# A change to a kernel

A Trainium2 kernel in raw Bass. Each change is traced through the code before it is run; then its result is given, and at the end why.

## The inputs

From the reference program:

~~~python
D_MODEL = 1024
BATCH = 1
SEQ = 512
DEPTH = 2
HEAD_DIM = 64
Q_BLOCK = 128
ROPE_THETA = 10000.0
NORM_EPS = 1e-6
A_HEADS = 8
A_KV_HEADS = 2
IDX_HEADS = 4
IDX_DIM = 64
DSA_TOPK = 256
B_HEADS = 8
B_KV_HEADS = 2
SWA_WINDOW = 128
C_HEADS = 8
C_KV_HEADS = 2
CMP_STRIDE = 16
CMP_LEN = 2 * CMP_STRIDE
CMP_HIDDEN = 128
SLC_BLOCK = 64
SLC_TOPN = 16
NSA_WINDOW = 512
D_HEADS = 8
Q_LORA = 256
KV_LORA = 128
NOPE_DIM = 64
ROPE_DIM = 32
V_DIM = 64
N_EVEN = (DEPTH + 1) // 2
N_ODD = DEPTH // 2
AB_SPLITS = (A_HEADS * HEAD_DIM, A_KV_HEADS * HEAD_DIM, A_KV_HEADS * HEAD_DIM, IDX_HEADS * IDX_DIM, IDX_DIM, IDX_HEADS, A_HEADS * HEAD_DIM, B_HEADS * HEAD_DIM, B_KV_HEADS * HEAD_DIM, B_KV_HEADS * HEAD_DIM, B_HEADS * HEAD_DIM)
AB_COLS = sum(AB_SPLITS)
AB_WIDTH = (A_HEADS + B_HEADS) * HEAD_DIM
CD_SPLITS = (C_HEADS * HEAD_DIM,) + (C_KV_HEADS * HEAD_DIM,) * 6 + (C_HEADS * 3, C_HEADS * HEAD_DIM, Q_LORA, KV_LORA, ROPE_DIM, D_HEADS * V_DIM)
DEPTH_2 = 4
N_MOD = 6
def setup_inputs(seed=0):
    out = dict(first_inputs(seed))
    for name, value in second_inputs(seed + 1).items():
        if name != "x":
            out[name + "_2"] = value
    return out
def setup_inputs(seed=0):
    import zlib
    import numpy as np
    out = dict(_drawn_inputs(seed))
    spreads = {}
    factors = {}
    for name, (base, spread) in spreads.items():
        noise = np.random.default_rng([zlib.crc32(name.encode()), seed]).standard_normal(out[name].shape)
        drawn = base * np.exp(spread * noise) if base else spread * noise
        out[name] = jnp.asarray(drawn.astype(out[name].dtype))
    for name, factor in factors.items():
        out[name] = (out[name] * factor).astype(out[name].dtype)
    return out
~~~

## The kernel

This version passes the check below. Parts that the changes do not touch are left out, as marked.

~~~python
from contextlib import ExitStack
import numpy as np
import concourse.bass as bass
from concourse import mybir
F32 = mybir.dt.float32
BF16 = mybir.dt.bfloat16
ALU = mybir.AluOpType
ACT = mybir.ActivationFunctionType
AX = mybir.AxisListType.X
P = 128
D = 1024
KD = D // P
S = 512
C = 256
ST = S // P
# ... lines 16 to 19 left out
RING = 3
# ... lines 21 to 52 left out
    out, at = np.zeros((n, n), np.float32), 0
# ... lines 54 to 93 left out
    pairs = np.zeros((P, P), np.float32)
# ... lines 95 to 136 left out
    def __init__(self, pairs, out, taker, op, dst, arg=None, tile=None, first=0):
        self.first = first
        self.tile = tile
        self.pairs, self.out, self.taker, self.op, self.dst, self.arg = pairs, out, taker, op, dst, arg
def build_program(nc, dram, out_dram, stages_kept=10000):
    ctx = ExitStack()
    with ctx:
        def sb(name, shape, dt=F32):
            return ctx.enter_context(nc.sbuf_tensor(name, shape, dt))
        def sem(name):
            return ctx.enter_context(nc.semaphore(name))
        ARENA = 24960
        X = sb("X", [P, KD, S])
        H = sb("H", [P, KD, S])
        CX = sb("CX", [P, KD, C])
        CH = sb("CH", [P, KD, C])
# ... lines 153 to 173 left out
        psum = ctx.enter_context(nc.psum_tensor("psum", [P, 8 * BANK], F32))
        def bank(b, n=BANK, at=0):
            return psum[:, b * BANK + at:b * BANK + at + n]
# ... lines 177 to 179 left out
        top = [0]
        def reserve(n, at=None):
            if at is not None:
                top[0] = at
            a = arena[:, top[0]:top[0] + n]
            top[0] += n
            assert top[0] <= ARENA, top[0]
            return a
# ... lines 188 to 190 left out
        weights_in = [sem(f"weights_in{i}") for i in range(RING)]
        tile_ready, act_took, dve_took = sem("tile_ready"), sem("act_took"), sem("dve_took")
        ada_summed, ada_ready, ada_taken = sem("ada_summed"), sem("ada_ready"), sem("ada_taken")
        squares_ready, mean_ready, sd_ready = sem("squares_ready"), sem("mean_ready"), sem("sd_ready")
        square_read, scaled_ready, norm_ready = sem("square_read"), sem("scaled_ready"), sem("norm_ready")
# ... lines 196 to 199 left out
        exp_done, turned = sem("exp_done"), sem("turned")
        copied = sem("copied")
        o_ready, o_taken = sem("o_ready"), sem("o_taken")
        pv_done = sem("pv_done")
        bias_in, bias_used = [sem("bias_in0"), sem("bias_in1")], sem("bias_used")
        idx_ready, relu_ready, idx_taken = sem("idx_ready"), sem("relu_ready"), sem("idx_taken")
        scratch_in, out_done = sem("scratch_in"), sem("out_done")
        q_ready, context_in = sem("q_ready"), sem("context_in")
# ... lines 208 to 213 stand in the diff
            shape = view.shape
            n = 1
            for d in shape[1:]:
                n *= d
            assert n <= SLOT, shape
            blocks.append((view, n, upper))
            return len(blocks) - 1
        def slot(b, k):
            return ring[:, b % RING, 0:blocks[b][1]].rearrange("p (k n) -> p k n", k=k)
# ... lines 223 to 225 left out
        def start_ada(layer):
            ada_left.extend((layer, j) for j in range(12))
        def next_ada():
            if not ada_left:
                return None
            layer, j = ada_left.pop(0)
            b = block(dram["ada_w"][layer, :, 512 * j:512 * j + 512].rearrange("(k p) n -> p k n", p=P))
            return b, layer, j
        def stage(kind, **kw):
            kw["kind"] = kind
            kw.setdefault("loads", [])
            stages.append(kw)
            return kw
        def wide(src, tiles_of, k=KD, cols=512, width=None, rides_from=0, **kw):
            total = width or src.shape[1]
            groups_ = []
            for c0 in range(0, total, cols):
                c1 = min(total, c0 + cols)
                b = block(src[:, c0:c1].rearrange("(k p) n -> p k n", p=P))
                groups_.append([b, (c0, c1)])
                a = next_ada() if c0 // cols >= rides_from else None
                groups_[-1].append(a)
            st = stage("project", groups=[], **kw)
            for b, (c0, c1), a in groups_:
                st["groups"].append((b, tiles_of(b, c0, c1), a))
            return st
        def t_tile(b, k, col, width, act, n, taker, op, dst, arg=None, part=0, tile=None):
            w = slot(b, k)
            return Tile([(w[:, i, col:col + width], act[:, i, 0:n]) for i in range(k)],
                        (part, width, n), taker, op, dst, arg, tile)
        def n_tile(b, k, col, width, act, tt, taker, op, dst, arg=None):
# ... lines 257 to 259 left out
        def norm(src, dst, n, gain, shift=None, sq=None):
            stage("norm", src=src, dst=dst, n=n, gain=gain, shift=shift, sq=sq)
        low_arena = arena[:, 0:KD * S].rearrange("p (t s) -> p t s", s=S)
# ... lines 263 to 265 left out
        top[0] = 0
# ... lines 267 to 277 left out
        stage("project", groups=[(b, [t_tile(b, KD, P * j, P, H, S, "act", "copy", dst)
                                      for j, dst in enumerate((QI[:, 0], QI[:, 1], KI[:, 0]))]
                                  + [n_tile(b, KD, 3 * P, 4, H, tt, "act", "scale", WI[:, tt, :], 1.0 / 16)
                                     for tt in range(ST)], None)],
              loads=[(rope_t, dram["rope_ab"]), (hn_t, dram["hn_pair"])])
# ... lines 283 to 293 left out
        def headnorm(tiles, n, consts, rows, parts, swap=None, cos=None, sin=None, wk=None):
            stage("headnorm", tiles=tiles, n=n, consts=consts, rows=rows, parts=parts, swap=swap, cos=cos, sin=sin,
                  wk=wk)
# ... lines 297 to 309 left out
        def attention(passes, wk, keys_max, loads=()):
            stage("attention", passes=passes, wk=wk, keys_max=keys_max, loads=list(loads))
        def attn_pass(q, k, v, keys, pv, dst=None, z=None, masks=None, first=True, last=True, n=S, gate=None, sink=None,
                      clamp=False, bias=None, krows=P, split=True):
# ... lines 314 to 331 left out
        top[0] = 0
# ... lines 333 to 369 left out
        for c0, c1 in ((0, 512), (512, 1024), (1024, 1536), (1536, 2048), (2048, 2488), (2488, 2744)):
# ... lines 371 to 404 left out
        top[0] = shared
# ... lines 406 to 436 left out
        wide(dram["cd_out"], lambda b, c0, c1: residual_tiles(b, c0, c1, X, H, S, None))
        while ada_left:
            stage("project", groups=[(None, [], next_ada())])
        def mod(layer, chunk, v):
# ... lines 441 to 469 stand in the diff
        prep(0, True)
        norm(X, H, S, sg(0, 0), mod(0, 0, 0), sq=low_arena)
        norm(CX, CH, C, sg(0, 1), mod(0, 0, 1))
        top[0] = 0
# ... lines 474 to 518 left out
        def at_out(b, c0, c1):
            out = []
            out += residual_tiles(b, c0, c1, X, H, S, mod(0, 2, 0))
# ... lines 522 to 528 stand in the diff
        top[0] = 0
        work = reserve(7680)
        QN = reserve(8 * S).rearrange("p (t s) -> p t s", s=S)
        KN = reserve(8 * (S + C)).rearrange("p (t s) -> p t s", s=S + C)
# ... lines 533 to 550 left out
        for t in range(8):
            passes.append(attn_pass(
                lambda g, q0, q1, t=t: QN[:, t, q0:q1], lambda g, k0, k1, t=t: KN[:, t, k0:k1],
                lambda g, kt, t=t: VN[:, kt, HD * (2 * t + g):HD * (2 * t + g) + HD],
                lambda qt: (0, 6), [(kt, 0, S) for kt in range(6)], H[:, t],
# ... lines 556 to 562 stand in the diff
        UP = S + TAPS - 1
        U = reserve(KD * UP).rearrange("p (t s) -> p t s", s=UP)
# ... lines 565 to 573 left out
        stage("conv", U=U, CV=CV, sig=SIG, taps=work[:, 0:TAPS * P].rearrange("p (t n) -> p t n", t=TAPS))
        stage("layernorm", src=CV, dst=H, sq=SIG)
        wide(dram["pw2"], lambda b, c0, c1: [
# ... lines 577 to 594 stand in the diff
                prs = []
                for tt in range(ST):
# ... lines 597 to 608 stand in the diff
        used = []
        freed_by = []
        n_tiles = n_ada = n_normed = n_squares = 0
        n_took = dict(act=0, dve=0)
        x_done = {}
        for s_, st in enumerate(stages):
# ... lines 615 to 622 left out
                for b, tiles, a in st["groups"]:
# ... lines 624 to 636 left out
            elif st["kind"] == "down":
                st["hid_done"] = hid_done
                for half, kb, b, a in st["groups"]:
# ... lines 640 to 642 left out
                    if kb == 3:
                        for m in range(4):
                            n_took["dve"] += 1
                            x_done[4 * half + m] = n_took["dve"]
                    if a:
                        n_ada += 1
                        used.append(a[0])
# ... lines 650 to 655 stand in the diff
            elif st["kind"] in ("norm", "layernorm"):
                n_normed += KD
# ... lines 658 to 666 left out
        for st in stages:
# ... lines 668 to 671 left out
        for st in stages:
# ... lines 673 to 675 left out
        def gate(eng, own, s):
# ... lines 677 to 707 left out
        landed = []
# ... lines 709 to 731 left out
        def relu_buffer(wk, qt, h):
            at = 2 * S + 4 * P * sum(t + 1 for t in range(1, qt)) + h * (qt + 1) * P
            return wk[:, at:at + (qt + 1) * P]
        @nc_block.tensor
        def _(pe):
            tiles_made = [0]
# ... lines 738 to 743 stand in the diff
                pe.wait_ge(weights_in[b % RING], landed[b])
            def modulation(a):
                layer, j = a[1], a[2]
                pe.wait_ge(ada_summed, n["ada"] + 1)
                if n["ada"] >= 1:
                    pe.wait_ge(ada_taken, n["ada"])
                vs = ada_vectors(layer, j)
                for v in range(vs):
                    for m in range(4):
                        last = nc.tensor.matmul(bank(7)[:, 2 * m + v:2 * m + v + 1], partial[:, v, P * m:P * m + P],
                                                ones[:, :], start=(v == 0 and m == 0), stop=(v == vs - 1 and m == 3),
                                                skip_group_check=True)
                last.then_inc(ada_ready, 1)
                n["ada"] += 1
            def ride(a):
                if pending:
                    modulation(pending.pop())
                if a:
                    pending.append(a)
            def project(st):
                waited = 0
                for b, tiles, a in st["groups"]:
# ... lines 766 to 786 left out
            def down(st):
                hid, hidc = st["hid"], st["hidc"]
                for half, kb, b, a in st["groups"]:
                    weights(b)
                    w = slot(b, KD)
                    for m in range(4):
# ... lines 793 to 796 left out
                        for k in range(KD):
# ... lines 798 to 800 left out
                            last = nc.tensor.matmul(bank(m), w[:, k, P * m:P * m + P], hid[:, KD * kb + k, :],
                                                    start=(kb == 0 and k == 0), stop=(kb == 3 and k == KD - 1))
                        if hidc is not None:
                            for k in range(KD):
                                last = nc.tensor.matmul(bank(4 + m // 2, C, C * (m % 2)), w[:, k, P * m:P * m + P],
                                                        hidc[:, KD * kb + k, :], start=(kb == 0 and k == 0 and m % 2 == 0),
                                                        stop=(kb == 3 and k == KD - 1), skip_group_check=True)
                        if kb == 3 or m == 3:
                            last.then_inc(tile_ready, 1)
                            tiles_made[0] += 1
                        if kb == 3:
# ... lines 812 to 817 stand in the diff
                    pe.wait_ge(norm_ready, st["norm0"])
                if st["sq"] is not None:
                    pe.wait_ge(sumsq_ready, n["sumsq"] + 1)
                    for i in range(ST):
                        last = nc.tensor.matmul(bank(6)[:, i:i + 1], st["sq"][:, 0, P * i:P * i + P], mean_d[:, 0:1],
                                                start=(i == 0), stop=(i == ST - 1), skip_group_check=True)
                    last.then_inc(mean_ready, 1)
# ... lines 825 to 829 left out
                for k in range(KD):
                    pe.wait_ge(squares_ready, n["sq"] + k + 1)
                    last = nc.tensor.matmul(bank(6, st["n"]), mean_d[:, :], st["dst"][:, k, 0:st["n"]],
# ... lines 833 to 835 left out
            def headnorm(st):
# ... lines 837 to 839 left out
                for i in range(len(normed)):
                    pe.wait_ge(squares_ready, n["sq"] + i + 1)
                    last = nc.tensor.matmul(bank(0, N)[0:rows], st["consts"](i)[0], sqb[0:parts, i % 2, 0:N],
# ... lines 843 to 958 left out
            def compress(st):
                wk = st["wk"]
                F = wk[:, 0:4 * CMP_HALF * NCMP].rearrange("p (v l n) -> p v l n", v=2, l=CMP_HALF)
# ... lines 962 to 1010 left out
            def conv(st):
# ... lines 1012 to 1020 left out
            def layernorm(st):
                for k in range(KD):
                    last = nc.tensor.matmul(bank(0), mean_d[:, :], st["src"][:, k, :], start=(k == 0), stop=(k == KD - 1))
                last.then_inc(misc_pe, 1)
                n["misc"] += 1
                for k in range(KD):
                    pe.wait_ge(squares_ready, n["sq"] + k + 1)
# ... lines 1028 to 1037 stand in the diff
                f = work_of.get(st["kind"])
                if f:
                    f(st)
                pe.sem_inc(stage_of["pe"], 1)
        @nc_block.scalar
# ... lines 1043 to 1048 stand in the diff
            def settle():
                if steps[0]:
                    act.wait_ge(act_steps, steps[0])
            def preload(function):
                step(nc.scalar.activation(unused[:, :], eps, function))
            def project(st):
# ... lines 1055 to 1058 left out
                for b, tiles, a in st["groups"]:
                    for t in tiles:
# ... lines 1061 to 1064 left out
                        part, rows, cols = t.out
                        at = (n["tile"] - 1) % PROJ_BANKS * BANK
# ... lines 1067 to 1079 left out
                        elif t.op == "relu2":
                            step(nc.scalar.activation(t.dst, src, ACT.Relu))
                            settle()
                            nc.scalar.activation(t.dst, t.dst, ACT.Square).then_inc(act_took, 1)
                        n["read"] += 1
                for dst, src in st.get("extra", []):
                    step(nc.scalar.activation(dst, src, ACT.Copy))
                if n["read"]:
# ... lines 1088 to 1093 stand in the diff
                if st["src"] is CX:
                    act.wait_ge(context_in, 16)
                for k in range(KD):
                    if st["sq"] is not None:
                        act.wait_ge(dve_took, st["x_done"][k])
                    nc.scalar.activation(into[:, k, 0:N], st["src"][:, k, 0:N], ACT.Square).then_inc(squares_ready, 1)
                n["norm"] += 1
                act.wait_ge(mean_ready, n["norm"])
                cols = N if st["sq"] is None else ST
                nc.scalar.activation(sd[:, 0:cols], bank(6, cols), ACT.Sqrt, bias=eps).then_inc(sd_ready, 1)
                n["normed"] += KD
                if st["shift"] is not None:
                    for k in range(KD):
                        act.wait_ge(scaled_ready, n["scaled"] + k + 1)
                        nc.scalar.activation(st["dst"][:, k, 0:N], st["dst"][:, k, 0:N], ACT.Identity,
                                             bias=st["shift"](k)).then_inc(norm_ready, 1)
                    act.wait_ge(norm_ready, n["normed"])
                    n["scaled"] += KD
            def headnorm(st):
# ... lines 1113 to 1210 left out
            def conv(st):
# ... lines 1212 to 1222 left out
            def layernorm(st):
# ... lines 1224 to 1227 left out
                act.wait_ge(mean_ready, n["norm"])
                nc.scalar.activation(sd[:, :], bank(1), ACT.Sqrt, bias=eps).then_inc(sd_ready, 1)
                for k in range(KD):
                    act.wait_ge(scaled_ready, n["scaled"] + k + 1)
                    nc.scalar.activation(st["dst"][:, k, :], st["dst"][:, k, :], ACT.Silu, bias=V("cv_lnb")[:, k:k + 1],
                                         scale=V("cv_lng")[:, k:k + 1]).then_inc(norm_ready, 1)
# ... lines 1234 to 1240 stand in the diff
                step(nc.scalar.activation(cond[:, :, v], V(name), ACT.Silu))
            step(nc.scalar.activation(identb[:, :], ident[:, :], ACT.Copy))
            for half in range(2):
# ... lines 1244 to 1265 left out
        def _(dve):
            steps = [0]
            n = dict(tile=0, took=0, ada=0, unit=0, pair=0, spread=0, swap=0, cos=0, sd=0, idx=0, scaled=0, rope=0, yn=0, pv=0, diag=0)
            def step(ins):
                ins.then_inc(dve_steps, 1)
                steps[0] += 1
            def settle():
                dve.wait_ge(dve_steps, steps[0])
            def chain(ins):
# ... lines 1275 to 1280 stand in the diff
                    vs = ada_vectors(layer, j)
                    dve.wait_ge(ada_ready, n["ada"] + 1)
                    bias = V(f"ada_b{layer}")[:, 4 * j:4 * j + 4].unsqueeze(2).to_broadcast([P, 4, vs])
                    nc.vector.tensor_tensor(mods[:, layer % 2, 4 * j:4 * j + 4, 0:vs],
                                            bank(7)[:, 0:8].rearrange("p (m v) -> p m v", v=2)[:, :, 0:vs], bias,
                                            ALU.add).then_inc(ada_taken, 1)
                    n["ada"] += 1
                if a:
                    b, layer, j = a
# ... lines 1290 to 1293 left out
                    for k in range(KD):
                        for v in range(vs):
# ... lines 1296 to 1298 left out
                            else:
                                dve.wait_ge(dve_steps, steps[0] - vs + 1)
                                ins = nc.vector.scalar_tensor_tensor(partial[:, v, :], w[:, k, :], cond[:, k, v:v + 1],
# ... lines 1302 to 1312 left out
                for b, tiles, a in st["groups"]:
# ... lines 1314 to 1340 left out
            def down(st):
                for half, kb, b, a in st["groups"]:
                    if kb < 3:
                        n["tile"] += 1
                    else:
                        for m in range(4):
# ... lines 1347 to 1350 left out
                            ins = nc.vector.scalar_tensor_tensor(X[:, o, :], bank(m), st["gate"](o), X[:, o, :], ALU.mult,
# ... lines 1352 to 1363 left out
            def norm(st):
                N = st["n"]
                dve.wait_ge(sd_ready, n["sd"] + 1)
                if st["src"] is CX:
                    dve.wait_ge(context_in, 16)
                if st["sq"] is None:
                    chain(nc.vector.reciprocal(rstd[:, 0:N], sd[:, 0:N]))
                    by = rstd[:, 0:N]
                else:
                    chain(nc.vector.reciprocal(sd[:, ST:2 * ST], sd[:, 0:ST]))
                    nc.vector.scalar_tensor_tensor(
                        rstd[:, :].rearrange("p (t q) -> p t q", t=ST), ident[:, :].unsqueeze(1).to_broadcast([P, ST, P]),
                        float(D), sd[:, ST:2 * ST].unsqueeze(2).to_broadcast([P, ST, P]), ALU.mult,
                        ALU.mult).then_inc(rstd_diagonal, 1)
                    n["diag"] += 1
                    dve.wait_ge(rstd_ready, n["diag"])
                    by = bank(6)
                for k in range(KD):
                    nc.vector.scalar_tensor_tensor(st["dst"][:, k, 0:N], st["src"][:, k, 0:N], st["gain"](k),
                                                   by, ALU.mult, ALU.mult
                                                   ).then_inc(norm_ready if st["shift"] is None else scaled_ready, 1)
                n["sd"] += 1
                if st["shift"] is None:
                    dve.wait_ge(norm_ready, st["norm0"] + KD)
                else:
                    n["scaled"] += KD
                    dve.wait_ge(scaled_ready, n["scaled"])
# ... lines 1391 to 1477 left out
                        nc.vector.tensor_scalar(pb, pb, by, p["gate"](j), ALU.mult, ALU.mult).then_inc(probs_ready, 1)
# ... lines 1479 to 1488 left out
                        nc.vector.tensor_tensor(p["dst"][:, 0:N], src, p["z"][:, 0:N], ALU.mult).then_inc(o_taken, 1)
                    else:
                        nc.vector.tensor_copy(p["dst"][:, 0:N], src).then_inc(o_taken, 1)
# ... lines 1492 to 1530 left out
            def compress(st):
                wk = st["wk"]
                F = wk[:, 0:4 * CMP_HALF * NCMP].rearrange("p (v l g n) -> p v l g n", v=2, l=CMP_HALF, g=2)
                step(nc.vector.tensor_copy(cmpmb[:, :, 0:NCMP], cmpm[:, :, :]))
                for v, (own, pe_) in enumerate(((KC, "pe_k"), (VC, "pe_v"))):
                    dve.wait_ge(misc_pe, v + 1)
                    for g in range(2):
                        for half in range(2):
# ... lines 1539 to 1544 left out
                            ins = nc.vector.tensor_tensor(F[lo:lo + HD, v, :, g, :], win, add, ALU.add)
# ... lines 1546 to 1568 left out
            def conv(st):
# ... lines 1570 to 1582 left out
            def layernorm(st):
                dve.wait_ge(misc_pe, st["pe0"] + 1)
                for k in range(KD):
                    nc.vector.tensor_tensor(st["src"][:, k, :], st["src"][:, k, :], bank(0), ALU.subtract).then_inc(centred, 1)
# ... lines 1587 to 1589 left out
                for k in range(KD):
                    nc.vector.tensor_tensor(st["dst"][:, k, :], st["src"][:, k, :], rstd[:, :],
                                            ALU.mult).then_inc(scaled_ready, 1)
# ... lines 1593 to 1599 stand in the diff
            step(nc.vector.memset(ones[:, :], 1.0))
            step(nc.vector.memset(eps, EPS))
# ... lines 1602 to 1607 left out
            for s, st in enumerate(stages):
# ... lines 1609 to 1613 left out
                settle()
                dve.sem_inc(stage_of["dve"], 1)
# ... lines 1616 to 1622 stand in the diff
                                   rpb_table[2 * t + g].rearrange("c r j -> c (r j)")).then_inc(bias_in[t % 2], 16)
            for s, st in enumerate(stages):
                follows = st["kind"] in ("prep", "conv") or (st["kind"] == "norm" and st["sq"] is not None)
                if s == 0 or not follows:
                    gate(pool, "pool", s)
                if st["kind"] == "norm" and st["sq"] is not None:
                    N = st["n"]
                    for k in range(1, KD):
                        pool.wait_ge(squares_ready, st["sq0"] + k + 1)
                        if k > 1:
                            pool.wait_ge(pool_steps, pool_count)
                        ins = nc.gpsimd.tensor_tensor(st["sq"][:, 0, 0:N], st["sq"][:, 0, 0:N], st["sq"][:, k, 0:N],
                                                      ALU.add)
                        if k < KD - 1:
                            ins.then_inc(pool_steps, 1)
# ... lines 1638 to 1643 stand in the diff
                        u = st["U"][:, k, TAPS // 2:TAPS // 2 + S]
                        nc.gpsimd.tensor_tensor(u, u, st["sig"][:, k, :], ALU.mult).then_inc(glu_done, 1)
# ... lines 1646 to 1707 left out
    half, full = pair_order(grouped), pair_order(at_heads)
# ... lines 1709 to 1763 left out
    dram = {n: nc.dram_tensor(f"in_{n}", a.shape, mybir.dt.from_np(a.dtype), kind="ExternalInput").ap()
            for n, a in arrays.items()}
# ... lines 1766 to 1769 left out
~~~

## The check

Each version is built for the chip and then run in the instruction-level simulator with its race detector on. The run must end, and the outputs must be finite and agree with the reference within bounds. A version can fail by a data race, a semaphore race, a deadlock, NaN or inf, wrong values, a read of memory that it has not written, or a refusal by the build. The simulator fills memory that was never written with NaN and refuses most reads of bytes that still belong to an earlier tile. The race detector takes semaphore waits and drains, with what follows from them, as order. Queue order serves between TensorE's matmuls and transposes, except in the row-tile case below; on another engine it does not order a compute instruction's write after an earlier compute instruction's read, whatever the distance. It also counts as data races, when nothing orders them, two engines on one PSUM bank and 32-partition quadrant, reads included; two matmuls from different row tiles of one tiling mode into one bank and quadrant; and two Pool instructions in which different Q7 cores both read or both write the same 16 partitions, the cores being counted from each operand's start partition. A wait on an engine's compute instruction covers its earlier compute instructions. Most reads of SBUF or PSUM bytes last written under another tensor's name are refused, padding included.

## Change 1, to the kernel above

~~~diff
--- before.py
+++ after.py
@@ -208,6 +208,10 @@
         rstd_diagonal, rstd_ready = sem("rstd_diagonal"), sem("rstd_ready")
         glu_done, taps_ready, taps_used = sem("glu_done"), sem("taps_ready"), sem("taps_used")
         misc_pe, misc_act, misc_dve = sem("misc_pe"), sem("misc_act"), sem("misc_dve")
+        product_ready, s_sums, s3_made, t_made = sem("product_ready"), sem("s_sums"), sem("s3_made"), sem("t_made")
+        t1_copied, t5_copied, c11_out, c12_out = sem("t1_copied"), sem("t5_copied"), sem("c11_out"), sem("c12_out")
+        c21_out, c22_out, u2_out, u3_out = sem("c21_out"), sem("c22_out"), sem("u2_out"), sem("u3_out")
+        hid_out, x22_out = sem("hid_out"), sem("x22_out")
         rpb_table = nc.dram_tensor("rpb_table", (16, GRID, 15, GRID), F32).ap()
         stages, blocks = [], []
         def block(view, upper=None):
@@ -441,29 +445,82 @@
             return lambda k: mods[:, layer % 2, chunk * KD + k, v:v + 1]
         def sg(half, v):
             return lambda k: sgain[:, half, v, k:k + 1]
-        def mlp(layer, with_ctx, loads=(), after_tables=False):
+        def mlp_ctx(layer):
             norm(X, H, S, sg(1, 0), mod(layer, 3, 0), sq=low_arena)
-            if with_ctx:
-                norm(CX, CH, C, sg(1, 1), mod(layer, 3, 1))
-            start_ada(layer + 1) if layer < 3 else None
+            norm(CX, CH, C, sg(1, 1), mod(layer, 3, 1))
+            start_ada(layer + 1)
             top[0] = 0
             hid = reserve(32 * S).rearrange("p (t s) -> p t s", s=S)
-            hidc = reserve(32 * C).rearrange("p (t s) -> p t s", s=C) if with_ctx else None
+            hidc = reserve(32 * C).rearrange("p (t s) -> p t s", s=C)
             def up(b, c0, c1):
                 out = []
                 out += [t_tile(b, KD, P * j, P, H, S, "act", "relu2", hid[:, c0 // P + j]) for j in range(4)]
-                if with_ctx:
-                    out += [t_tile(b, KD, P * j, P, CH, C, "act", "relu2", hidc[:, c0 // P + j]) for j in range(4)]
+                out += [t_tile(b, KD, P * j, P, CH, C, "act", "relu2", hidc[:, c0 // P + j]) for j in range(4)]
                 return out
-            wide(dram["mlp_w1"][layer], up, after_tables=after_tables)
+            wide(dram["mlp_w1"][layer], up, after_tables=True)
             groups = []
             for half in range(2):
                 for kb in range(4):
                     b = block(dram["mlp_w2"][layer, 1024 * kb:1024 * kb + 1024, 512 * half:512 * half + 512]
                               .rearrange("(k p) n -> p k n", p=P))
                     groups.append((half, kb, b, next_ada()))
-            stage("down", groups=groups, hid=hid, hidc=hidc, gate=mod(layer, 5, 0), gatec=mod(layer, 5, 1),
-                  loads=list(loads))
+            stage("down", groups=groups, hid=hid, hidc=hidc, gate=mod(layer, 5, 0), gatec=mod(layer, 5, 1))
+        FIRST_ORDER, ORDER = (1, 2, 5, 6, 3, 7, 4), (1, 5, 2, 6, 3, 7, 4)
+        HOME = {1: 0, 2: 0, 5: 1, 3: 1, 6: 2, 7: 3, 4: 4}
+        FAST_BANKS = 7
+        units = []
+        HALF = S // 2
+        def fast_mlp(layer):
+            norm(X, H, S, sg(1, 0), mod(layer, 3, 0), sq=low_arena)
+            start_ada(layer + 1) if layer < 3 else None
+            top[0] = 0
+            hid = reserve(16 * S).rearrange("p (t s) -> p t s", s=S)
+            td = [reserve(8 * HALF).rearrange("p (t s) -> p t s", s=HALF) for _ in range(3)]
+            sums = [[reserve(1024) for _ in range(3)] for _ in range(2)]
+            tmp = {n: reserve(S) for n in ("t1", "t5", "u2", "u3", "c", "v")}
+            tu = [CX[:, 0:4], CX[:, 4:8], CH[:, 0:4], CH[:, 4:8]]
+            st = stage("fast", units=[], sums=sums, tmp=tmp, hid=hid)
+            t_sets = n_hid = 0
+            for half in range(2):
+                for up in (True, False):
+                    k, mt = (KD // 2, 2) if up else (KD, 1)
+                    act, t = (H, tu) if up else (hid, [td[0], td[1], hid[:, 0:8, HALF:S], td[2]])
+                    if not up or half == 0:
+                        t_sets += 4
+                    for j in range(4):
+                        if up:
+                            view = dram["mlp_w1"][layer, :, 2048 * half + 512 * j:2048 * half + 512 * j + 512]
+                        else:
+                            view = dram["mlp_w2"][layer, 2048 * half:2048 * half + 2048, 256 * j:256 * j + 256]
+                        b = block(view.rearrange("(k p) n -> p k n", p=P))
+                        w = slot(b, 2 * k)
+                        mh = mt * P
+                        s1, s2, s4 = (x.rearrange("p (k n) -> p k n", k=k) for x in sums[len(units) % 2])
+                        a11, a12, a21, a22 = w[:, 0:k, 0:mh], w[:, k:, 0:mh], w[:, 0:k, mh:], w[:, k:, mh:]
+                        first = j == 0 and not (up and half)
+                        u = dict(id=len(units), b=b, a=next_ada(), k=k, mt=mt, up=up, j=j, half=half, first=first,
+                                 order=FIRST_ORDER if first else ORDER, t=t, t_sets=t_sets, act=act,
+                                 chase=up and first, hid0=n_hid,
+                                 blocks=(a11, a12, a21, a22), s=(s1, s2, s4),
+                                 pairs={1: (a11, act[:, 0:k, 0:HALF]), 2: (a12, act[:, k:2 * k, 0:HALF]),
+                                        3: (s4, act[:, k:2 * k, HALF:S]), 4: (a22, t[3]), 5: (s1, t[0]), 6: (s2, t[1]),
+                                        7: (a21, t[2])})
+                        if up:
+                            n_hid += 4
+                            u["dst"] = [[hid[:, 4 * j + 2 * i:4 * j + 2 * i + 2, HALF * c:HALF * c + HALF]
+                                         for c in range(2)] for i in range(2)]
+                        else:
+                            u["dst"] = [[X[:, 2 * j + i, HALF * c:HALF * c + HALF] for c in range(2)] for i in range(2)]
+                            u["gate"] = [mod(layer, 5, 0)(2 * j + i) for i in range(2)]
+                        u["bank"] = [(5 * u["id"] + i) % FAST_BANKS for i in range(5)]
+                        u["cols"] = mt * HALF
+                        units.append(u)
+                        st["units"].append(u)
+        def product(u, p):
+            return 7 * u["id"] + u["order"].index(p) + 1
+        def shaped(x, u):
+            x = x[:, 0:u["cols"]]
+            return x.rearrange("p (m n) -> p m n", m=2) if u["mt"] == 2 else x
         def prep(layer, with_ctx):
             stage("prep", layer=layer, needs=[(0, 0), (1, 0)] + ([(0, 1)] if with_ctx else [])
                   + ([(1, 1)] if layer == 0 else []))
@@ -522,7 +579,7 @@
             out += residual_tiles(b, c0, c1, CX, CH, C, mod(0, 2, 1))
             return out
         wide(dram["at_o"], at_out)
-        mlp(0, True, after_tables=True)
+        mlp_ctx(0)
         prep(1, True)
         norm(X, H, S, sg(0, 0), mod(1, 0, 0), sq=H)
         norm(CX, CH, C, sg(0, 1), mod(1, 0, 1))
@@ -556,7 +613,7 @@
                 bias=lambda j, t=t: bias_buf[:, t % 2, (ROWS - 1 - j) * GRID:(ROWS - 1 - j) * GRID + S]))
         attention(passes, work, 768)
         wide(dram["na_o"], lambda b, c0, c1: residual_tiles(b, c0, c1, X, H, S, mod(1, 2, 0)))
-        mlp(1, False)
+        fast_mlp(1)
         prep(2, False)
         norm(X, H, S, sg(0, 0), mod(2, 0, 0), sq=H)
         top[0] = 0
@@ -577,18 +634,19 @@
             t_tile(b, KD, P * j, P, H, S, "dve", "residb", X[:, c0 // P + j],
                    (V("cv_b2")[:, c0 // P + j:c0 // P + j + 1], mod(2, 2, 0)(c0 // P + j), SIG[:, j % 2]), tile=c0 // P + j)
             for j in range(4)])
-        dg = reserve(2 * 512, at=32 * S).rearrange("p (k n) -> p k n", k=2)
-        dq = reserve(ST * 2 * S).rearrange("p (k n) -> p k n", k=ST)
-        mlp(2, False, loads=[(dg, dram["dft_group"].rearrange("(k p) n -> p k n", p=P)),
-                             (dq, dram["dft_seq"].rearrange("(k p) n -> p k n", p=P))])
+        fast_mlp(2)
         prep(3, False)
         norm(X, H, S, sg(0, 0), mod(3, 0, 0), sq=H)
         top[0] = 0
         FA = reserve(ST * 4 * 512).rearrange("p (t g n) -> p t g n", t=ST, g=4)
         tmpf = reserve(2 * S).rearrange("p (t s) -> p t s", s=S)
+        dg_b = block(dram["dft_group"].rearrange("(k p) n -> p k n", p=P))
+        dg = slot(dg_b, 2)
         tl = [Tile([(H[:, 2 * g + k, tt * P:tt * P + P], dg[:, k, :]) for k in range(2)], (0, P, 512), "act", "copy",
                    FA[:, tt, g, :], first=2 * g) for g in range(4) for tt in range(ST)]
-        stage("project", groups=[(None, tl, None)])
+        stage("project", groups=[(dg_b, tl, None)])
+        dq_b = block(dram["dft_seq"].rearrange("(k p) n -> p k n", p=P))
+        dq = slot(dq_b, ST)
         tl = []
         for g in range(4):
             for d2 in range(2):
@@ -597,12 +655,12 @@
                     prs.append((FA[:, tt, g, d2 * P:d2 * P + P], dq[:, tt, 0:S]))
                     prs.append((FA[:, tt, g, GW + d2 * P:GW + d2 * P + P], dq[:, tt, S:2 * S]))
                 tl.append(Tile(prs, (0, P, S), "act", "copy", H[:, 2 * g + d2]))
-        stage("project", groups=[(None, tl, None)])
+        stage("project", groups=[(dq_b, tl, None)])
         wide(dram["ft_w"], lambda b, c0, c1: [
             t_tile(b, KD, P * j, P, H, S, "dve", "residb", X[:, c0 // P + j],
                    (V("ft_b")[:, c0 // P + j:c0 // P + j + 1], mod(3, 2, 0)(c0 // P + j), tmpf[:, j % 2]), tile=c0 // P + j)
             for j in range(4)])
-        mlp(3, False)
+        fast_mlp(3)
         norm(X, H, S, lambda k: V("final_g")[:, k:k + 1], sq=H)
         assert not ada_left
         del stages[stages_kept:]
@@ -650,6 +708,19 @@
                         freed_by.append((ada_summed, n_ada))
             elif st["kind"] == "conv":
                 st["u_done"] = list(hid_done)
+            elif st["kind"] == "fast":
+                st["norm_x"] = n_normed - KD
+                for u in st["units"]:
+                    used.append(u["b"])
+                    freed_by.append((product_ready, 7 * u["id"] + 7))
+                    if u["a"]:
+                        n_ada += 1
+                        used.append(u["a"][0])
+                        freed_by.append((ada_summed, n_ada))
+                    if not u["up"]:
+                        for i in range(2):
+                            n_took["dve"] += 1
+                            x_done[2 * u["j"] + i] = n_took["dve"]
             elif st["kind"] == "compress":
                 used += st["wblocks"]
                 freed_by += [(misc_pe, 3), (misc_pe, 5), (misc_pe, 4), (misc_pe, 6)]
@@ -738,6 +809,7 @@
             bank_freed = {}
             pending = []
             taken = {"act": 0, "dve": 0}
+            t_base, hid_base = [0], [0]
             n = dict(block=0, ada=0, norm=0, sq=0, mean=0, spread=0, swap=0, unit=0, pair=0, pas=0, idx=0, down=0,
                      yn=0, rope=0, sumsq=0, misc=0, split=0)
             def weights(b):
@@ -812,6 +884,44 @@
                             taken["dve"] += 1
                             bank_freed[m] = bank_freed[4 + m // 2] = (dve_took, taken["dve"])
                     ride(a)
+            def fast(st):
+                for u in st["units"]:
+                    weights(u["b"])
+                    k, n_units = u["k"], u["id"]
+                    for p in u["order"]:
+                        at = u["bank"][HOME[p]]
+                        opens = p not in (2, 3)
+                        if opens and at in bank_freed:
+                            pe.wait_ge(*bank_freed[at])
+                        if p == 2:
+                            pe.wait_ge(t1_copied, n_units + 1)
+                        if p == 3:
+                            pe.wait_ge(t5_copied, n_units + 1)
+                            pe.wait_ge(s_sums, 3 * n_units + 3)
+                        if p in (5, 6):
+                            pe.wait_ge(s_sums, 3 * n_units + p - 4)
+                        if p == 7:
+                            pe.wait_ge(s3_made, n_units + 1)
+                        if p >= 4 and u["first"]:
+                            pe.wait_ge(t_made, t_base[0] + u["t_sets"] - 4 + {5: 1, 6: 2, 7: 3, 4: 4}[p])
+                        if u["first"] and not u["up"] and p < 4:
+                            pe.wait_ge(hid_out, hid_base[0] + u["hid0"] - (8 if p == 1 else 0))
+                        w, x = u["pairs"][p]
+                        for m in range(u["mt"]):
+                            out = bank(at, HALF, HALF * m)
+                            for i in range(k):
+                                if u["chase"] and m == 0 and p < 3:
+                                    pe.wait_ge(norm_ready, st["norm_x"] + (p - 1) * k + i + 1)
+                                last = nc.tensor.matmul(out, w[:, i, P * m:P * m + P], x[:, i, :],
+                                                        start=(opens and m == 0 and i == 0), stop=(i == k - 1),
+                                                        skip_group_check=True)
+                        last.then_inc(product_ready, 1)
+                    taken["dve"] += 0 if u["up"] else 2
+                    for i, sm in enumerate((c11_out, c12_out, u2_out, u3_out, c21_out)):
+                        bank_freed[u["bank"][i]] = (sm, n_units + 1)
+                    ride(u["a"])
+                t_base[0] += st["units"][-1]["t_sets"]
+                hid_base[0] += 32
             def norm_sum(st):
                 if st["sd0"]:
                     pe.wait_ge(sd_ready, st["sd0"])
@@ -1028,10 +1138,10 @@
                     last = nc.tensor.matmul(bank(1), mean_d[:, :], st["sq"][:, k, :], start=(k == 0), stop=(k == KD - 1))
                 last.then_inc(mean_ready, 1)
                 n["sq"] += KD
-            work_of = dict(project=project, down=down, norm=norm_sum, headnorm=headnorm, attention=attention, dsa=dsa,
+            work_of = dict(project=project, down=down, fast=fast, norm=norm_sum, headnorm=headnorm, attention=attention, dsa=dsa,
                            compress=compress, latnorm=latnorm, rpb=rpb, conv=conv, layernorm=layernorm)
             for s, st in enumerate(stages):
-                if s == 0 or not (st["kind"] in ("norm", "down", "prep", "conv") or st.get("chases") or st.get("beside")):
+                if s == 0 or not (st["kind"] in ("norm", "down", "prep", "conv", "fast") or st.get("chases") or st.get("beside")):
                     gate(pe, "pe", s)
                 elif tables_before[s] > tables_before[s - 1]:
                     pe.wait_ge(tables_in, tables_before[s])
@@ -1043,6 +1153,7 @@
         def _(act):
             steps = [0]
             n = dict(tile=0, sq=0, mean=0, unit=0, read=0, scaled=0, idx=0, misc_pe=0, misc_act=0, norm=0, pv=0, normed=0)
+            hid_base = [0]
             def step(ins):
                 ins.then_inc(act_steps, 1)
                 steps[0] += 1
@@ -1088,6 +1199,40 @@
                     act.wait_ge(act_took, n["read"])
             def down(st):
                 n["tile"] += 14
+            def fast(st):
+                tmp = st["tmp"]
+                def relu2(u, dst, src):
+                    step(nc.scalar.activation(dst, src, ACT.Relu))
+                    settle()
+                    nc.scalar.activation(dst, dst, ACT.Square).then_inc(hid_out, 1)
+                for u in st["units"]:
+                    n_units = u["id"]
+                    for p in u["order"]:
+                        if p == 1:
+                            act.wait_ge(product_ready, product(u, 1))
+                            act.wait_ge(u2_out, n_units)
+                            nc.scalar.activation(tmp["t1"][:, 0:u["cols"]], bank(u["bank"][0], u["cols"]),
+                                                 ACT.Copy).then_inc(t1_copied, 1)
+                        if p == 5:
+                            act.wait_ge(product_ready, product(u, 5))
+                            act.wait_ge(c22_out, n_units)
+                            nc.scalar.activation(tmp["t5"][:, 0:u["cols"]], bank(u["bank"][1], u["cols"]),
+                                                 ACT.Copy).then_inc(t5_copied, 1)
+                        if p == 2 and u["up"]:
+                            act.wait_ge(product_ready, product(u, 2))
+                            dst = u["dst"][0][0]
+                            nc.scalar.activation(dst, shaped(bank(u["bank"][0]), u), ACT.Relu).then_inc(c11_out, 1)
+                            act.wait_ge(c11_out, n_units + 1)
+                            nc.scalar.activation(dst, dst, ACT.Square).then_inc(hid_out, 1)
+                    if u["up"]:
+                        act.wait_ge(c12_out, n_units + 1)
+                        relu2(u, u["dst"][0][1], u["dst"][0][1])
+                        act.wait_ge(c22_out, n_units + 1)
+                        relu2(u, u["dst"][1][1], u["dst"][1][1])
+                        act.wait_ge(c21_out, n_units + 1)
+                        relu2(u, u["dst"][1][0], u["dst"][1][0])
+                act.wait_ge(hid_out, hid_base[0] + 32)
+                hid_base[0] += 32
             def norm(st):
                 N = st["n"]
                 into = st["dst"] if st["sq"] is None else st["sq"]
@@ -1234,7 +1379,7 @@
                 n["scaled"] += KD
                 n["normed"] += KD
                 act.wait_ge(norm_ready, n["normed"])
-            work_of = dict(project=project, down=down, norm=norm, headnorm=headnorm, attention=attention, dsa=dsa,
+            work_of = dict(project=project, down=down, fast=fast, norm=norm, headnorm=headnorm, attention=attention, dsa=dsa,
                            compress=compress, latnorm=latnorm, rpb=rpb, conv=conv, layernorm=layernorm)
             act.wait_ge(inputs_in, 16 * 6)
             for v, name in enumerate(("c", "c_ctx")):
@@ -1275,6 +1420,97 @@
                 step(ins)
                 settle()
             pending = []
+            t_base, hid_base = [0], [0]
+            sums_ahead = [0]
+            def weight_sums(u):
+                a11, a12, a21, a22 = u["blocks"]
+                s1, s2, s4 = u["s"]
+                base = 3 * u["id"]
+                dve.wait_ge(weights_in[u["b"] % RING], landed[u["b"]])
+                if u["id"] >= 2:
+                    dve.wait_ge(product_ready, 7 * u["id"] - 7)
+                nc.vector.tensor_tensor(s1, a21, a22, ALU.add).then_inc(s_sums, 1)
+                dve.wait_ge(s_sums, base + 1)
+                nc.vector.tensor_tensor(s2, s1, a11, ALU.subtract).then_inc(s_sums, 1)
+                dve.wait_ge(s_sums, base + 2)
+                nc.vector.tensor_tensor(s4, a12, s2, ALU.subtract).then_inc(s_sums, 1)
+                sums_ahead[0] = u["id"] + 1
+            def token_sums(st, u, which):
+                k, act, t = u["k"], u["act"], u["t"]
+                base = t_base[0] + u["t_sets"] - 4
+                b11, b12, b21, b22 = (act[:, 0:k, 0:HALF], act[:, 0:k, HALF:S], act[:, k:2 * k, 0:HALF],
+                                      act[:, k:2 * k, HALF:S])
+                if 1 in which:
+                    if u["up"]:
+                        dve.wait_ge(norm_ready, st["norm_x"] + k)
+                    else:
+                        dve.wait_ge(hid_out, hid_base[0] + u["hid0"] - 8)
+                        if u["half"]:
+                            dve.wait_ge(product_ready, 7 * u["id"] - 28)
+                    nc.vector.tensor_tensor(t[0], b12, b11, ALU.subtract).then_inc(t_made, 1)
+                if 2 in which:
+                    if u["up"]:
+                        dve.wait_ge(norm_ready, st["norm_x"] + 2 * k)
+                    else:
+                        dve.wait_ge(hid_out, hid_base[0] + u["hid0"])
+                    dve.wait_ge(t_made, base + 1)
+                    nc.vector.tensor_tensor(t[1], b22, t[0], ALU.subtract).then_inc(t_made, 1)
+                    nc.vector.tensor_tensor(t[2], b22, b12, ALU.subtract).then_inc(t_made, 1)
+                    dve.wait_ge(t_made, base + 2)
+                    nc.vector.tensor_tensor(t[3], b21, t[1], ALU.subtract).then_inc(t_made, 1)
+            def fast(st):
+                tmp, us = st["tmp"], st["units"]
+                if sums_ahead[0] <= us[0]["id"]:
+                    weight_sums(us[0])
+                token_sums(st, us[0], (1, 2))
+                for i, u in enumerate(us):
+                    n_units, cols, banks = u["id"], u["cols"], u["bank"]
+                    after = us[i + 1] if i + 1 < len(us) else None
+                    t1, u2, u3, c, v = (tmp[x][:, 0:cols] for x in ("t1", "u2", "u3", "c", "v"))
+                    if not u["up"]:
+                        dve.wait_ge(product_ready, product(u, 2))
+                        nc.vector.scalar_tensor_tensor(u["dst"][0][0], bank(banks[0], cols), u["gate"][0], u["dst"][0][0],
+                                                       ALU.mult, ALU.add).then_inc(c11_out, 1)
+                    dve.wait_ge(product_ready, product(u, 6))
+                    dve.wait_ge(t1_copied, n_units + 1)
+                    nc.vector.tensor_tensor(u2, bank(banks[2], cols), t1, ALU.add).then_inc(u2_out, 1)
+                    if after:
+                        weight_sums(after)
+                        if after["first"]:
+                            token_sums(st, after, (1,))
+                    dve.wait_ge(product_ready, product(u, 3))
+                    dve.wait_ge(u2_out, n_units + 1)
+                    to = u["dst"][0][1] if u["up"] else c
+                    nc.vector.tensor_tensor(to, shaped(bank(banks[1]), u), shaped(tmp["u2"], u),
+                                            ALU.add).then_inc(c12_out, 1)
+                    if not u["up"]:
+                        dve.wait_ge(c12_out, n_units + 1)
+                        nc.vector.scalar_tensor_tensor(u["dst"][0][1], c, u["gate"][0], u["dst"][0][1], ALU.mult,
+                                                       ALU.add).then_inc(dve_took, 1)
+                    dve.wait_ge(product_ready, product(u, 7))
+                    dve.wait_ge(c22_out, n_units)
+                    nc.vector.tensor_tensor(u3, bank(banks[3], cols), u2, ALU.add).then_inc(u3_out, 1)
+                    dve.wait_ge(product_ready, product(u, 4))
+                    dve.wait_ge(u3_out, n_units + 1)
+                    to = u["dst"][1][0] if u["up"] else c
+                    nc.vector.tensor_tensor(to, shaped(bank(banks[4]), u), shaped(tmp["u3"], u),
+                                            ALU.add).then_inc(c21_out, 1)
+                    if not u["up"]:
+                        dve.wait_ge(c22_out, n_units + 1)
+                        nc.vector.scalar_tensor_tensor(u["dst"][1][1], v, u["gate"][1], u["dst"][1][1], ALU.mult,
+                                                       ALU.add).then_inc(x22_out, 1)
+                        dve.wait_ge(c21_out, n_units + 1)
+                        nc.vector.scalar_tensor_tensor(u["dst"][1][0], c, u["gate"][1], u["dst"][1][0], ALU.mult,
+                                                       ALU.add).then_inc(dve_took, 1)
+                        n["took"] += 2
+                    if after and after["first"]:
+                        token_sums(st, after, (2,))
+                    ride(u["a"])
+                t_base[0] += us[-1]["t_sets"]
+                hid_base[0] += 32
+                dve.wait_ge(dve_took, n["took"])
+                if n["ada"]:
+                    dve.wait_ge(ada_taken, n["ada"])
             def ride(a):
                 if pending:
                     layer, j = pending.pop()[1:]
@@ -1593,7 +1829,7 @@
                 n["sd"] += 1
                 n["scaled"] += KD
                 dve.wait_ge(scaled_ready, n["scaled"])
-            work_of = dict(project=project, down=down, norm=norm, headnorm=headnorm, attention=attention, dsa=dsa,
+            work_of = dict(project=project, down=down, fast=fast, norm=norm, headnorm=headnorm, attention=attention, dsa=dsa,
                            compress=compress, latnorm=latnorm, prep=prep, conv=conv, layernorm=layernorm)
             step(nc.vector.memset(mean_d[:, :], 1.0 / D))
             step(nc.vector.memset(small[:, :], 0.0))
@@ -1616,7 +1852,7 @@
         @nc_block.gpsimd
         def _(pool):
             n = dict(yn=0, rope=0, swap=0, unit=0, split=0)
-            pool_count = 0
+            pool_count = n_downs = 0
             def load_bias(t):
                 for g in range(2):
                     pool.dma_start(bias_buf[HD * g:HD * g + HD, t % 2, 0:15 * GRID],
@@ -1638,6 +1874,29 @@
                             pool_count += 1
                         else:
                             ins.then_inc(sumsq_ready, 1)
+                if st["kind"] == "fast":
+                    def third_sum(u):
+                        a11, _, a21, _ = u["blocks"]
+                        pool.wait_ge(s_sums, 3 * u["id"] + 1)
+                        nc.gpsimd.tensor_tensor(a21, a11, a21, ALU.subtract).then_inc(s3_made, 1)
+                    us, tmp = st["units"], st["tmp"]
+                    third_sum(us[0])
+                    for i, u in enumerate(us):
+                        if i + 1 < len(us):
+                            third_sum(us[i + 1])
+                        n_units = u["id"]
+                        pool.wait_ge(u3_out, n_units + 1)
+                        pool.wait_ge(t5_copied, n_units + 1)
+                        if u["up"]:
+                            to = u["dst"][1][1]
+                        else:
+                            to = tmp["v"][:, 0:u["cols"]]
+                            if n_downs:
+                                pool.wait_ge(x22_out, n_downs)
+                            n_downs += 1
+                        nc.gpsimd.tensor_tensor(to, shaped(tmp["u3"], u), shaped(tmp["t5"], u),
+                                                ALU.add).then_inc(c22_out, 1)
+                    pool.wait_ge(c22_out, us[-1]["id"] + 1)
                 if st["kind"] == "conv":
                     for k in range(KD):
                         pool.wait_ge(act_took, st["u_done"][k])
~~~

### Trace

**Step 1. Hunks in order.**
- Semaphores: adds `product_ready`, `s_sums`, `s3_made`, `t_made`, the `*_out` set, `t1_copied`, `t5_copied`.
- Builder: `mlp` splits into `mlp_ctx` (layer 0) and `fast_mlp` (layers 1 to 3). The latter takes arena space for `hid`, `td`, `sums`, `tmp`, puts `tu` in CX/CH, and rotates banks modulo `FAST_BANKS = 7`.
- Callers: layers 1, 2, 3 change. `dg` and `dq` move from arena loads to ring slots.
- Bookkeeping: `used`, `freed_by`, `x_done`, `norm_x` for "fast".
- PE: a `fast` body and no stage gate for it.
- ACT: copies of t1 and t5, relu and square of hid.
- DVE: weight sums, token sums, combinations, X updates.
- Pool: `third_sum`, C22.

**Step 2. Algebra.** The sums are S1=A21+A22, S2=S1-A11, S4=A12-S2, S3=A11-A21. T1=B12-B11, T2=B22-T1, T3=B22-B12, and t[3]=B21-T2. Bank 0 of a unit holds P1+P2=C11. U2=P6+t1, and U2+(P5+P3)=C12. U3=U2+P7, U3+t5=C22, U3+P4=C21 with the sign of t[3] reversed. All four outputs are right.

**Step 3. Space and shapes.** hid 8192, td 3·2048 to 14336, sums 6·1024 to 20480, tmp 6·512 to 23552. This is under 24960 by 1408 words, or 5632 bytes. Up slots are 8·512 and down slots 16·256, both 4096. `dft_seq` is 4·1024, also 4096. A unit's output is at most 2·256 = 512 columns, one bank.

**Step 4. Are flags right with two halves m in a bank?** `start=(opens and m == 0 and i == 0)`. P1 clears the bank's bits once, m=1 overwrites on clear bits, and P2 accumulates on set ones. The Trainium skill's PSUM page states this bit behaviour. P2 waits `t1_copied`, P3 waits `t5_copied`, so no copy reads a partial mixture.

**Step 5. Weight slots.** Unit 0: `s_sums` goes 1, 2, 3. Pool overwrites a21 after `s_sums >= 1`, when s1 has read it. P7 waits `s3_made >= 1`. Unit 2 reuses sums set 0 after `product_ready >= 7`, which is unit 0 complete. Last unit 47 waits 322 = 7·46, unit 45 complete. The refill of a slot waits `7*id+7`, and P3 and P7 had waited for the DVE and Pool readers.

**Step 6. Can weight look-ahead deadlock in a ring of three?** Blocks run u0, a0, u1, a1. u1 needs the slot of the block before u0, freed by an earlier stage or ride. a0 needs the one before that. For a middle unit i, u(i+1) needs a(i-1), summed in the ride at the end of unit i-1. No cycle arises.

**Step 7. Token sums.** `t_sets` is 4 for up half 0, 8 for down half 0, 8 for up half 1, 12 for down half 1; the base grows by 12. For unit 4, `hid0` is 16: P1 waits 8 and P2 waits 16. t[2] overwrites b12 in place after `t_made` shows t[0] finished. Unit 12 waits `7*12-28 = 56`, units 0 to 7 done, before rewriting td. Counts agree.

**Step 8. Does `c11_out`, raised by ACT in up units and DVE in down ones, race?** Unit 3's ACT increment precedes its square, and unit 4's P2 waits `hid_out` 16 before DVE may increment. Unit 7's DVE increment precedes `u2_out` 8, which ACT awaits in unit 8's t1 copy before its own. These handovers are ordered.

**Step 9. Temporaries.** DVE rewrites u2 after the preceding unit's `u3_out` wait, covering the c12 and u3 reads. u3 additionally waits `c22_out`. Its c21 reader is covered by the later `u2_out` wait. c is rewritten after `u3_out`, v after `x22_out`, t1 after `u2_out`, t5 after `c22_out`. X updates of half 1 come after many completed DVE waits, and `x_done` counts two per down unit as DVE does.

**Step 10. Which bank does each stage open in, and who still holds it?** The banks are `(5 * u["id"] + i) % FAST_BANKS`. Layer 1 starts at id 0 with 0, 1, 2, 3, 4. Layer 2 starts at id 16: 80 % 7 = 3, so 3, 4, 5, 6, 0. Layer 3 starts at id 32: 160 % 7 = 6, so 6, 0, 1, 2, 3. P1 has HOME 0, hence layer 3's very first product writes bank 6.

The norm just before it, with `sq=low_arena`, sets `by = bank(6)`. DVE reads that bank in each of eight `scalar_tensor_tensor` instructions, k = 0 to 7, each raising `scaled_ready`. ACT follows each with an Identity that raises `norm_ready`.

**Step 11. Does anything hold P1 until the eighth read?** "fast" is in the ungated list on PE. The chase wait for p=1, m=0, i=0 is `norm_ready >= norm_x + 1`, which proves only DVE's k=0 read. DVE's reads for k=1 to 7 are left unordered. Even i=3 proves four reads only.

The other guard is `bank_freed[at]`. Unit 30 starts at 150 % 7 = 3 and set bank 6 to `(u3_out, 31)`; unit 31 uses 1 to 5. That entry belongs to layer 2 and is long satisfied. A `bank_freed[6]` entry or a wait for all eight reads made inside `norm_sum`, in left-out lines 825 to 829, could order this; no printed line makes one. `weights` waits only for the DMA.

**Step 12. Layer 2's start.** Bank 6 there is P7's, after `t_made` waits that DVE reaches only beyond its whole norm. Layer 1's unit 0 avoids bank 6, and unit 1 (5, 6, 0, 1, 2) comes after those waits as well. Only id 32 is exposed.

**Step 13. End of a stage.** The next norm writes bank 6 after squares that wait `dve_took` for every X tile, covering the last units' reads.

**Step 14. Weighing.** The arithmetic, ring and counters close. The exposed access is PE's P1 of unit 32 into bank 6 while DVE still scales from bank 6 for k≥1. It is a write against unordered reads and also a shared bank and quadrant. The first matmul would also overwrite the rstd broadcast, so values could be wrong too, but the race detector should report first. The forecast is a data race, with the left-out norm lines as the remaining doubt.

Verdict before the run: it fails with a data race (chance of passing: 22 in 100).

### Result

The version failed with a data race.

~~~text
PsumBankConflict: PSUM bank conflict (core 0): PE WRITE(psum) and the earlier DVE READ(psum) both use PSUM bank 6, partitions 0-31, and nothing orders them: the earlier instruction is DVE instruction #2849 and engine PE is only synchronized with DVE instructions through #2842.
Prior Instruction I-23251 : DVE TensorScalarPtr out=[dt.float32@H_set+3584:[[4096, 128], [1, 512]]] in=[dt.float32@X_set+3584:[[4096, 128], [1, 512]], dt.float32@sgain_set+23:[[32, 128], [1, 1]], dt.float32@psum_set+3072:[[4096, 128], [1, 512]]] op0=AluOpType.mult reverse0=False op1=AluOpType.mult reverse1=False apply_transpose=False is_tensor_scalar_addr=False is_scalar_tensor_tensor=True is_tensor_tensor_scan=False negate_second_output=False  update:S[scaled_ready]++1
Current Instruction I-11178 :  PE Matmult wait:S[norm_ready]>=105 out=[dt.float32@psum_set+3072:[[4096, 128], [1, 256]]] in=[dt.float32@H_set:[[4096, 128], [1, 256]], dt.float32@ring_set:[[12288, 128], [1, 128]]] start_tensor_calc=True stop_tensor_calc=False tile_size=(128, 128) tile_position=(0, 0) 
~~~

## Trying a fix

Steps 10 and 11 found it: `psum_set+3072` is bank 6, the DVE read #2849 (`H_set+3584`) is k=7, and PE's `norm_ready>=105` covers DVE only through #2842. The repair must hold this P1 until all eight reads, keeping banks and the other chases.

~~~diff
--- before.py
+++ after.py
@@ -892,4 +892,6 @@
                         at = u["bank"][HOME[p]]
                         opens = p not in (2, 3)
+                        if p == 1 and u["chase"] and at == 6:
+                            pe.wait_ge(norm_ready, st["norm_x"] + KD)
                         if opens and at in bank_freed:
                             pe.wait_ge(*bank_freed[at])
~~~

The eighth `norm_ready` of the stage comes from ACT after the eighth `scaled_ready`, so every DVE read of bank 6 precedes P1. P2 already waits for the same count, and the norm needs nothing more from PE, so no deadlock arises. Only unit 32 meets the condition. What remains is a fault further on in layer 3 or the final norm, or the values; layers 1 and 2 ran the same pattern without a reported race. Chance of passing: 86 in 100.

The patched version passed the check.

The passing run confirms that holding unit 32's P1 for all eight `norm_ready` increments removes this conflict, and no second fault shows; the version was not run on a chip. It cures the fault. Given up is layer 3's overlap of P1 and P2 with the norm; layers 1 and 2 keep theirs. `FAST_BANKS = 6` would be another place, keeping bank 6 out of the rotation, but no run tested it.

## Why change 1 failed

A TensorE write into a PSUM bank and quadrant that VectorE is reading must be ordered after the last read, not only after the first. The Trainium skill's PSUM page says that such an overlap in one bank and quadrant raises `PSUM_COLLISION` with wrong data. The change brings in the "fast" stage, which skips the stage gate on PE and whose unit 32 opens in the norm's bank. P1 also overwrites the rstd broadcast, so a chip could give wrong values too (not run).

The trace in hindsight. The forecast was right. Steps 10 and 11 decided it and hold. Step 11 left one doubt in the left-out lines of `norm_sum`; the failing run settles it, since nothing there ordered the pair. That the rest closes, as steps 5 to 9 argue, is supported by the patched version, which keeps those lines and passes. The overwritten broadcast named in step 14 is the same fault's second effect, and the patched version's wait removes it too.

To carry over. When PSUM banks rotate by a global counter and a stage starts on partial progress of the one before, compute, for every stage instance, the banks it writes before a wait covers the previous stage's last access, and compare them with the banks that the previous stage is still using.
